# A change to a kernel

A Trainium2 kernel in raw Bass. Each change is traced through the code before it is run; then its result is given, and at the end why.

## The inputs

From the reference program:

~~~python
D_MODEL = 2048
BATCH = 1
SEQ = 256
DEPTH = 2
N_META = 16
N_A = DEPTH // 2
N_B = DEPTH - N_A
HG_KDIM = 128
HG_HEADS = D_MODEL // HG_KDIM
HG_FDIM = HG_HEADS * HG_KDIM
HG_VDIM = D_MODEL // HG_HEADS
CHUNK = 64
FOX_HEADS = 16
FOX_HDIM = D_MODEL // FOX_HEADS
Q_BLOCK = 128
EPS = 1e-6
MASK_VALUE = -1e30
DEPTH_2 = 1
D_MIX = D_MODEL
CONV_CH = D_MIX // 2
HEAD_DIM = 64
N_Q_HEADS = (D_MIX - CONV_CH) // HEAD_DIM
N_KV_HEADS = 2
GQA_GROUP = N_Q_HEADS // N_KV_HEADS
ATTN_CH = N_Q_HEADS * HEAD_DIM
KV_CH = N_KV_HEADS * HEAD_DIM
IN_COLS = 2 * CONV_CH + ATTN_CH + 2 * KV_CH
CONV_K = 31
WINDOW = 128
BLOCK = 128
ROT_DIM = HEAD_DIM // 4
ROPE_THETA = 500000.0
N_KEYS = 128
N_EXPERTS = N_KEYS * N_KEYS
PEER_HEADS = 8
PEER_KEY_DIM = 256
PEER_HALF = PEER_KEY_DIM // 2
PEER_TOPK = 16
PEER_CHUNK = 128
_drawn_inputs = setup_inputs
def setup_inputs(seed=0):
    out = dict(first_inputs(seed))
    for name, value in second_inputs(seed + 1).items():
        if name != "x":
            out[name + "_2"] = value
    return out
def setup_inputs(seed=0):
    import zlib
    import numpy as np
    out = dict(_drawn_inputs(seed))
    spreads = {}
    factors = {'gamma_lb': 3.989,
     'a_out_norm': 2.921,
     'kv_norm': 5.494,
     'fox_b_f': 3.08,
     'fox_k_norm': 7.097,
     'b_norm': 5.394,
     'b_q_norm': 7.122,
     'norm1_g_2': 9.299,
     'conv_ln_g_2': 28.96,
     'conv_ln_b_2': 30.04,
     'q_norm_g_2': 31.841,
     'k_norm_g_2': 32.836,
     'attn_sinks_2': 57.656,
     'norm2_g_2': 21.488,
     'b_in_2': 8.0,
     'conv_dw_b_2': 8.0}
    for name, (base, spread) in spreads.items():
        noise = np.random.default_rng([zlib.crc32(name.encode()), seed]).standard_normal(out[name].shape)
        drawn = base * np.exp(spread * noise) if base else spread * noise
        out[name] = __import__('jax').numpy.asarray(drawn.astype(out[name].dtype))
    for name, factor in factors.items():
        out[name] = (out[name] * factor).astype(out[name].dtype)
    return out
~~~

## The kernel

This version passes the check below. Parts that the changes do not touch are left out, as marked.

~~~python
from contextlib import ExitStack
import numpy as np
import concourse.bass as bass
from concourse import mybir
ALU = mybir.AluOpType
ACT = mybir.ActivationFunctionType
F32 = mybir.dt.float32
F32R = mybir.dt.float32r
BF16 = mybir.dt.bfloat16
U32 = mybir.dt.uint32
I32 = mybir.dt.int32
AX_X = mybir.AxisListType.X
P = 128
D = 2048
KT = D // P
META = 16
SEQ = 256
L = META + SEQ
# ... lines 19 to 24 left out
CONV_T = 8
# ... lines 26 to 31 left out
T_HGRN = 0
T_AOUT = T_HGRN + 4 * HEADS
T_KV = T_AOUT + KT
T_FORGET = T_KV + 2 * HEADS
T_QZ = T_FORGET + 1
T_BOUT = T_QZ + 2 * HEADS
T_CONV = T_BOUT + KT
CONV_AT = (0, 2, 4, 6, 10, 13, 16, 19)
T_SWK = T_CONV + 8
T_SWV = T_SWK + 1
Q_AT = (12, 15, 18, 21, 22, 23, 24, 25)
T_WOUT = T_CONV + 2 * CONV_T + 2 + len(Q_AT)
# ... lines 44 to 50 stand in the diff
N_UP = (SEG - EARLY, SEG)
UP_AT = (EARLY, 0)
# ... lines 53 to 56 left out
STEP = 8
N_ACT = 18
PARAMS = {}
# ... lines 60 to 67 left out
CONSTS = {}
# ... lines 69 to 79 left out
def constants():
    c = np.zeros((P, N_CONSTS), np.float32)
    def put(name, a):
        at, n = CONSTS[name]
# ... lines 84 to 90 left out
    for base in (0, HD):
# ... lines 92 to 114 left out
    k1, k2 = np.arange(META + P)[None, :], np.arange(L)[None, :]
# ... lines 116 to 125 left out
def static(v):
    return isinstance(v, int)
def need(eng, sem, value):
    if not static(value) or value > 0:
        eng.wait_ge(sem, value)
def within(i, n):
    return not static(i) or 0 <= i < n
class Chain:
    def __init__(self, eng, sem):
        self.eng, self.sem, self.base, self.n = eng, sem, 0, 0
    def link(self, ins):
        ins.then_inc(self.sem, 1)
        self.n += 1
        self.eng.wait_ge(self.sem, self.base + self.n)
# ... lines 140 to 149 left out
        self.base, self.n = total + (count - full - 1) * per, 0
# ... lines 151 to 154 left out
class Tile:
    def __init__(self, base, i, s, turn=4):
        self.q = (base + s) % 4
# ... lines 158 to 167 stand in the diff
def build(nc, hT_in, params_in, consts_in, masks_in, pos_in, keys_in, w_in, u_in, v_in, out):
    with ExitStack() as ctx:
        def sem(name):
            return ctx.enter_context(nc.semaphore(name))
        def tensor(stack, name, shape, dt=F32, **kw):
            return stack.enter_context(nc.sbuf_tensor(name, shape, dt, **kw))
# ... lines 174 to 177 left out
        e = Named()
        with ExitStack() as st:
# ... lines 180 to 185 stand in the diff
        raw = tensor(ctx, "raw", [P, 4, D])
        tensor(ctx, "gap", [P, P + 16])
# ... lines 188 to 195 stand in the diff
        bank = [ctx.enter_context(nc.psum_tensor(f"bank{i}", [P, 512], F32)) for i in range(4)]
        bank_pair = [ctx.enter_context(nc.psum_tensor(f"banks{i}", [P, 2, 512], F32)) for i in (4, 6)]
        bank += [pair[:, i, :] for pair in bank_pair for i in range(2)]
        g = Named()
        with ExitStack() as st:
            (g.qr, g.fr, g.vr, g.zr, g.qs, g.fg, g.kk, g.zs, g.sq_q, g.sq_f, g.sq_z, g.logf, g.cum, g.dmid, g.dlast,
             g.e_mid, g.e_nmid, g.e_cum, g.e_last, g.qi, g.ki, g.qe, g.ks, g.osq, g.lnv, g.rn, g.on, g.mm) = (
                tensor(st, "g_" + name, [P, L]) for name in ("qr", "fr", "vr", "zr", "qs", "fg", "kk", "zs", "sq_q",
                                                             "sq_f", "sq_z", "logf", "cum", "dmid", "dlast", "e_mid",
                                                             "e_nmid", "e_cum", "e_last", "qi", "ki", "qe", "ks",
                                                             "osq", "lnv", "rn", "on", "mm"))
# ... lines 207 to 216 left out
        with ExitStack() as st:
# ... lines 218 to 232 left out
            with ExitStack() as s2:
                (f.qr, f.qn, f.zr, f.zz, f.mm) = (
                    tensor(s2, "fq_" + name, [P, SEQ]) for name in ("qr", "qn", "zr", "zz", "mm"))
                f.qsq, f.zsig, f.qrn = sq2[:, 0, 0:SEQ], sq2[:, 1, 0:SEQ], root[:, 0:SEQ]
                f.vs = tensor(s2, "f_vs", [P, L])
                f.pr = tensor(s2, "f_pr", [P, MASK_F])
                f.pt = tensor(s2, "f_pt", [P, 4, P])
                f.v1 = tensor(s2, "f_v1", [P, P])
# ... lines 241 to 257 stand in the diff
            c.nsink = tensor(st, "c_nsink", [P, 16])
            c.eye = tensor(st, "c_eye", [P, P], BF16)
            c.band = tensor(st, "c_band", [P, MASK_S], BF16)
            c.cv = tensor(st, "c_cv", [P, CONV_T, SEQ])
            c.v = tensor(st, "c_v", [P, 2, P])
# ... lines 263 to 268 stand in the diff
        e.gates = tensor(ctx, "e_gates", [P, 3, SEQ, 2], BF16)
        e.iota = tensor(ctx, "e_iota", [P, SUBKEYS], BF16)
        SPREAD_BYTES = STEP * (SUBKEYS + 4 * SEG)
        with ExitStack() as st:
# ... lines 273 to 284 left out
        with ExitStack() as st:
# ... lines 286 to 299 left out
            r.cf = tensor(st, "r_cf", [P, 2, GROUPS * TOPK, 2], BF16)
# ... lines 301 to 307 stand in the diff
        def con(name, rows=P):
            at, n = CONSTS[name]
            return consts[0:rows, at:at + n]
        token_at = {nc.scalar: 0, nc.vector: 0, nc.gpsimd: 0}
        def lone(eng):
# ... lines 313 to 322 left out
        def at3(t, j, cols=slice(None)):
            return t[:, bass.ds(j, 1), cols]
# ... lines 325 to 333 left out
        w_lo_done = [sem("w_lo_done0"), sem("w_lo_done1")]
        halves_done = sem("halves_done")
        evacuated = sem("evacuated")
        x_hi_done = sem("x_hi_done")
        x_split = sem("x_split")
# ... lines 339 to 348 left out
        cols_all, cols_q = slice(0, L), slice(META, L)
        block = ctx.enter_context(nc.Block())
# ... lines 351 to 362 stand in the diff
            n = cols.stop - cols.start
            need(te, evacuated, t.n - 1 - skipped)
            ps = bank[t.q % 2][:, 0:n] if ps is None else ps
            for half in halves:
# ... lines 367 to 373 stand in the diff
                    te.matmul(ps, hi, x[0][:, kk, cols], start=(kk == 0), stop=False)
# ... lines 375 to 381 stand in the diff
                te.wait_ge(w_loaded[t.q], 16 * t.m + 16)
            ps = bank[t.q % 2][:, 0:n]
            for kk in pieces:
                last = te.matmul(ps, raw[:, t.q, kk * P:(kk + 1) * P], x[:, kk, 0:n], start=(kk == 0),
                                 stop=(kk == KT - 1))
                if kk % 8 == 7:
                    last.then_inc(halves_done, 1)
        def landed(eng, t):
            eng.wait_ge(halves_done, 2 * t.n + 2)
        def proj_ps(t, n):
            return bank[t.q % 2][:, 0:n]
        SUM = bank[2]
# ... lines 394 to 402 stand in the diff
            t = Tile(base, 0, tile)
# ... lines 404 to 406 left out
            for kk in kks:
                if kk % 8 == 0:
                    te.wait_ge(w_lo_done[kk // 8], t.k + 1)
                te.wait_ge(x_split, SPLITS[base] - KT + kk + 1)
                slot, k = (2 * t.q + kk // 8) % 4, kk % 8
# ... lines 412 to 415 left out
                if kk == 7 and tile == 0:
                    last.then_inc(halves_done, 1)
                if kk == KT - 1:
                    last.then_inc(halves_done, 1 + tile)
        SQ_BEFORE = {T_AOUT: 4, T_BOUT: 4 + 16, T_WOUT: 4 + 32}
        def out_tensor(te, ch, spec):
            base, x, cols, _, _, _ = spec
            n = cols.stop - cols.start
            if base not in FIRST:
                te.wait_ge(x_split, SPLITS[base])
# ... lines 426 to 434 left out
        def out_sum(te, base, n):
            te.wait_ge(sq_added, ADDED_BEFORE[base] + KT)
            te.wait_ge(root_done, {T_AOUT: 1, T_BOUT: 2, T_WOUT: 3}[base])
# ... lines 438 to 443 left out
        def out_scalar(act, ch, spec):
            base, _, cols, gain, y, _ = spec
            n = cols.stop - cols.start
            def body(i):
                for s in range(4):
                    j, t = out_steps(base, i, s)
                    if splits_next(base, j) and not split_before(base, j):
                        split_hi(act, t.next())
# ... lines 452 to 463 stand in the diff
                            .then_inc(sq_done, 1)
# ... lines 465 to 472 left out
        def out_vector(ve, ch, spec, halves):
            base, _, cols, gain, y, nroot = spec
            n = cols.stop - cols.start
            def body(i):
                for s in range(4):
                    j, t = out_steps(base, i, s)
                    if within(j - 1, KT):
                        ve.wait_ge(halves_done, 2 * t.n)
                        ve.tensor_tensor(at3(hT, j - 1, cols), one3(bank[(t.q + 3) % 4 % 2][:, 0:n]),
                                         at3(hT, j - 1, cols), ALU.add).then_inc(evacuated, 1)
# ... lines 483 to 489 stand in the diff
                                                ALU.mult, ALU.subtract).then_inc(x_split, 1)
                    if within(j - 1, KT):
# ... lines 492 to 496 left out
                            ins = ve.tensor_tensor(root[:, 0:n], root[:, 0:n], sq2[:, (s - 1) % 2, 0:n], ALU.add)
# ... lines 498 to 504 stand in the diff
        ROOT_AFTER = {T_AOUT: 2, T_BOUT: 3, T_WOUT: 4}
        def out_pool(po, ch, spec, halves):
# ... lines 507 to 538 left out
        def hgrn_tensor(te, ch):
# ... lines 540 to 547 left out
            def first_half(t, half):
                ps = bank[t.q % 2][:, 0:L]
                te.wait_ge(w_lo_done[half], t.k + 1)
                slot = (2 * t.q + half) % 4
                for k in range(8):
                    kk = half * 8 + k
                    te.wait_ge(x_split, kk + 1)
# ... lines 555 to 558 left out
                last.then_inc(halves_done, 1)
# ... lines 560 to 570 left out
            def body(h):
# ... lines 572 to 584 left out
                if within(p, HEADS):
# ... lines 586 to 589 left out
                    te.transpose(B_VT[0:META, 2 * P:3 * P], g.vr[:, 0:META], con("ident")).then_inc(vT_done, 1)
# ... lines 591 to 1142 left out
        def conv_tile(k, gate):
            return Tile(T_CONV + CONV_AT[k] + gate, 0, 0)
        def conv_gate(act, k):
            act.wait_ge(evacuated, conv_tile(k, 1).n + 1)
            need(act, hconv_done, k)
            act.activation(c.sg[:], c.gr[:], ACT.Sigmoid, bias=par("b_in", CONV_T + k)).then_inc(csig_done, 1)
        def conv_evac_a(ve, k):
            landed(ve, conv_tile(k, 0))
            ve.tensor_tensor(c.ar[:], proj_ps(conv_tile(k, 0), SEQ), rinv[:, 0:SEQ], ALU.mult).then_inc(evacuated, 1)
        def conv_evac_g(ve, k):
            landed(ve, conv_tile(k, 1))
            need(ve, csig_done, k)
            ve.tensor_tensor(c.gr[:], proj_ps(conv_tile(k, 1), SEQ), rinv[:, 0:SEQ], ALU.mult).then_inc(evacuated, 1)
        def conv_steps(ve, k, first, part=(0, 1)):
            j = k + 1
            if first:
# ... lines 1159 to 1161 left out
                ve.tensor_copy(c.wt[:, 0:TAPS], par("conv_w", (j - 1) * TAPS, TAPS)).then_inc(wt_set, 1)
# ... lines 1163 to 1171 left out
            if not first and 1 in part:
# ... lines 1173 to 1181 left out
                ve.tensor_tensor(at3(c.cv, j - 1), one3(c.acc[:]), one3(c.acc1[:]), ALU.add).then_inc(cv_done, 1)
# ... lines 1183 to 1194 left out
        def side_sum(po, j):
            po.wait_ge(side_products_done, j)
            for m, w in enumerate((4, 2, 1)):
                ins = po.tensor_tensor(c.side[:, 0:w, :], c.side[:, 0:w, :], c.side[:, w:2 * w, :], ALU.add)
                if w > 1:
                    ins.then_inc(side_step, 1)
                    po.wait_ge(side_step, 2 * (j - 1) + m + 1)
            ins.then_inc(side_done, 1)
# ... lines 1203 to 1215 left out
        half_p = (slice(0, HD), slice(HD, P))
        BLOCKS = (slice(0, P), slice(P, MASK_S))
        X_ORDER = (("att", 0), ("att", 1), ("att", 2), ("att", 3), ("att", 4), ("att", 5), ("conv", 0), ("conv", 2),
                   ("att", 6), ("conv", 4), ("conv", 6), ("att", 7))
        CONV_SPLIT_AT = {8: (0, 2), 9: (4, 6)}
# ... lines 1221 to 1227 stand in the diff
                    return at
        def q_tile(j):
            return Tile(T_CONV + Q_AT[j], 0, 0)
        def swa_sum(te, j):
# ... lines 1232 to 1235 left out
            te.matmul(PS_SUM, c.mask[:, MASK_S + P:TAB_S], c.qsq[:], start=True, stop=True).then_inc(S.q_sum, 1)
        def swa_rot(te, j):
            te.wait_ge(S.q_n, j + 1)
            te.matmul(PS_ROT, c.mask[:, MASK_S:MASK_S + P], c.qn[:], start=True, stop=True).then_inc(S.q_rot, 1)
# ... lines 1240 to 1251 left out
        def swa_transposes(te, j):
# ... lines 1253 to 1256 left out
            if j == FREE:
                te.wait_ge(S.rstd, 1)
            for hh in range(2):
                for n in range(3):
                    at = slice(n * P, (n + 1) * P)
                    last = te.transpose(PS_TR[:, hh, at], c.pr[:, hh, at], con("ident"))
            last.then_inc(S.tr, 1)
        def swa_out(te, j):
# ... lines 1265 to 1267 left out
            else:
                te.wait_ge(x_split, x_count("att", j - 1))
# ... lines 1270 to 1274 left out
        def wout_piece(te, tile, k0):
            t = Tile(T_WOUT, 0, tile)
            if k0 == 8:
                te.wait_ge(evacuated, t.n - 1)
                te.wait_ge(w_lo_done[0], t.k + 1)
                te.wait_ge(w_lo_done[1], t.k + 1)
# ... lines 1281 to 1287 stand in the diff
                last = te.matmul(ps, lo, xa[0][:, kk, 0:SEQ], start=False, stop=(kk == KT - 1))
            if k0 == KT - 2:
                last.then_inc(halves_done, 2)
        def conv_sums(te):
            te.wait_ge(cv_done, CONV_T)
# ... lines 1293 to 1295 left out
        def conv_squares(te):
            for m in range(2):
                te.wait_ge(S.csq, m + 1)
                for k in range(4 * m, 4 * m + 4):
# ... lines 1300 to 1309 stand in the diff
            te.wait_ge(xn1_done, KT // 2)
            project_conv(0, 0, range(0, 8))
            out_sum(te, T_BOUT, SEQ)
# ... lines 1313 to 1323 stand in the diff
            project_conv(IN_PRELUDE - 1, 0, range(8, 16))
            project_conv(IN_PRELUDE - 1, 1, range(0, 8))
# ... lines 1326 to 1374 left out
        def swa_scalar(act, ch):
# ... lines 1376 to 1395 stand in the diff
            for s in range(1, NQ + 2):
                j = s - 1
                if j < NQ:
                    act.wait_ge(evacuated, q_tile(j).n + 1)
                    need(act, S.q_sum, j)
                    need(act, S.q_n, j)
# ... lines 1402 to 1407 stand in the diff
                    need(act, S.o, j)
                    for hh in range(2):
                        last = act.activation(c.pt[:, hh, :], PS_TR[:, hh, :], ACT.Copy)
                    last.then_inc(S.trc, 1)
# ... lines 1412 to 1417 stand in the diff
                    for m in range(2):
                        act.activation(c.side[:, 4 * m:4 * m + 4, :], c.cv[:, 4 * m:4 * m + 4, :], ACT.Square)\
                            .then_inc(S.csq, 1)
                if s == FREE + 3:
                    act.wait_ge(S.scaled, 1)
                    for k in range(CONV_T):
                        ins = act.activation(c.side[:, k, :], c.cv[:, k, :], ACT.Sigmoid, bias=par("ln_b", k),
                                             scale=par("ln_g", k))
# ... lines 1426 to 1428 left out
                if s in CONV_SPLIT_AT:
                    for k in CONV_SPLIT_AT[s]:
                        act.wait_ge(S.cm, k // 2 + 1)
                        act.activation(xa[0][:, k:k + 2, 0:SEQ], c.cv[:, k:k + 2, :], ACT.Copy)\
                            .then_inc(x_hi_done, 2)
                if s in (5, 6):
                    split_hi(act, Tile(T_WOUT, 0, s - 5))
                if 0 <= j:
                    act.wait_ge(S.o, j + 1)
                    act.activation(xa[0][:, CONV_T + j, 0:SEQ], PS_O, ACT.Copy).then_inc(x_hi_done, 1)
# ... lines 1439 to 1449 left out
        def q_root(act, ch, j, with_conv):
# ... lines 1451 to 1455 left out
            act.activation(c.qrn[:], c.qrn[:], ACT.Exp, scale=-0.5).then_inc(S.q_rn, 1)
            if with_conv:
                act.activation(c.rstd[:], c.rstd[:], ACT.Exp, scale=-0.5).then_inc(S.rstd, 1)
        def swa_vector(ve, ch):
            def lo_att(j):
                ve.wait_ge(x_hi_done, x_count("att", j))
                ve.tensor_tensor(xa[1][:, CONV_T + j, 0:SEQ], PS_O, xa[0][:, CONV_T + j, 0:SEQ].bitcast(F32),
                                 ALU.subtract).then_inc(x_split, 1)
            def lo_conv(k):
                ve.wait_ge(x_hi_done, x_count("conv", k))
                ve.tensor_tensor(xa[1][:, k:k + 2, 0:SEQ], c.cv[:, k:k + 2, :],
                                 xa[0][:, k:k + 2, 0:SEQ].bitcast(F32), ALU.subtract).then_inc(x_split, 2)
# ... lines 1468 to 1486 left out
            ve.tensor_scalar(c.half[:], c.t1[:], 0.5, None, ALU.mult).then_inc(S.table, 1)
# ... lines 1488 to 1490 left out
            ve.tensor_scalar(c.nsink[:], par("sinks", 0, 16), -1.0, None, ALU.mult)
            ch.link(ve.tensor_scalar(c.wt[:, TAPS:TAPS + 1], par("swq_g"), HD ** -0.5, None, ALU.mult))
# ... lines 1493 to 1501 stand in the diff
            conv_steps(ve, IN_PRELUDE - 2, False)
            ve.wait_ge(S.table, 2)
            ch.link(ve.tensor_tensor(c.cos[:], c.cos[:], c.cos[:], ALU.mult))
            ch.link(ve.tensor_scalar(c.cos[:], c.cos[:], -2.0, 1.0, ALU.mult, ALU.add))
            landed(ve, Tile(T_SWV, 0, 0))
            ve.tensor_tensor(c.vr[:], proj_ps(Tile(T_SWV, 0, 0), SEQ), rinv[:, 0:SEQ], ALU.mult).then_inc(evacuated, 1)
            ve.wait_ge(S.k_rn, 1)
# ... lines 1509 to 1514 stand in the diff
            conv_steps(ve, IN_PRELUDE - 1, True)
            for s in range(1, NQ + 2):
                j = s - 1
                k = IN_PRELUDE - 1 + s
# ... lines 1519 to 1540 left out
                if s == FREE + 1:
                    ve.wait_ge(S.mean, 1)
                    ve.scalar_tensor_tensor(c.cv[:], one3(PS_MEAN).broadcast_to([P, CONV_T, SEQ]),
                                            -1.0 / (CONV_T * P), c.cv[:], ALU.mult, ALU.add).then_inc(S.cen, 1)
                j = s - 1
                if j < NQ:
                    ve.wait_ge(S.q_rn, j + 1)
                    need(ve, S.q_rot, j)
                    ve.scalar_tensor_tensor(c.qn[:], c.q1[:], c.wt[:, TAPS:TAPS + 1], c.qrn[:], ALU.mult, ALU.mult)\
                        .then_inc(S.q_n, 1)
# ... lines 1551 to 1556 stand in the diff
                    conv_evac_g(ve, k)
                if s in CONV_SPLIT_AT:
# ... lines 1559 to 1571 left out
                if s == FREE + 2:
                    ve.wait_ge(S.rstd, 1)
# ... lines 1574 to 1578 left out
        def both(ap, j):
            return ap.rearrange("p (h n) -> p h n", h=2)[:, :, j:j + 1].broadcast_to([P, 2, 2])
        def rotary(ve, ch, src, dst, done):
            ve.tensor_tensor(dst[:], src[:], c.cos[:], ALU.mult)
# ... lines 1583 to 1593 stand in the diff
        B_SUB = (bank[3], bank[4])
        R_BANKS = (0, 1, 5, 6)
# ... lines 1596 to 1605 left out
        def route_tensor(te, ch):
            te.wait_ge(evacuated, T_PEERQ)
# ... lines 1608 to 1626 left out
        def keep(act, t, h, p):
# ... lines 1628 to 1630 left out
            act.activation(at3(e.coef, u), one3(e.hid[:, UP_KEPT[p] % 2, :]), ACT.Gelu).then_inc(kept, 1)
        def route_scalar(act, ch):
# ... lines 1633 to 1645 left out
            act.activation(e.gate[:], e.gate[:], ACT.Exp).then_inc(R.soft, 1)
        def route_vector(ve, ch):
# ... lines 1648 to 1715 left out
            ve.wait_ge(w_lo_done[0], T_PEERQ + 1 - NATIVE)
# ... lines 1717 to 1739 left out
        def top8(ve, ch, src, val, idx, tile=None):
            work = r.work[:, :, 0:src(0).shape[1]]
# ... lines 1742 to 1750 left out
        def next8(ve, ch, width, val, idx):
            work = r.work[:, :, 0:width]
# ... lines 1753 to 1768 left out
        STEPS = SEQ // STEP
# ... lines 1770 to 1777 left out
        def slots_scalar(act, ch):
# ... lines 1779 to 1783 left out
            act.activation(e.slot_gate, bank[4][:, 0:SEQ], ACT.Copy).then_inc(slots_in, 1)
# ... lines 1785 to 1789 left out
        STATIC_UP = 32
# ... lines 1791 to 1800 stand in the diff
            end = STATIC_UP if N_UP[g_] == STATIC_UP else STATIC_UP - 1
            plan, hid, act, gated = [], 0, 0, 0
            for j in range(end + 1):
# ... lines 1804 to 1815 left out
                rest = range(gated, j if j == end else gated)
# ... lines 1817 to 1820 left out
        def spread_step(te, g_, q):
            b, at = q % 2, q + g_ * STEPS
            te.wait_ge(cols_set, at + 1)
# ... lines 1824 to 1831 left out
        def up_project(te, t, ps):
            for half in range(2):
                te.wait_ge(w_lo_done[half], t.k + 1)
                slot = (2 * t.q + half) % 4
# ... lines 1836 to 1841 left out
                last.then_inc(halves_done, 1)
# ... lines 1843 to 1861 left out
        def spread_in_of(act, g_, q):
            first = EARLY if g_ == 0 else 0
            if g_ == 0:
                act.wait_ge(multiplied, q + 1)
            else:
                act.wait_ge(spread, q + g_ * STEPS + 1)
            act.activation(e.coef[:, first:SEG, q * STEP:(q + 1) * STEP],
                           S_BANKS[q % 2][:].rearrange("p (c e) -> p e c", c=STEP)[:, first:SEG, :], ACT.Copy)\
                .then_inc(spread_in, 1)
        def multiply_kept(ve, q):
            ve.wait_ge(spread, q + 1)
            if q == 0:
                ve.wait_ge(kept, EARLY)
            now = e.coef[:, 0:EARLY, q * STEP:(q + 1) * STEP]
            ve.tensor_tensor(now, S_BANKS[q % 2][:].rearrange("p (c e) -> p e c", c=STEP)[:, 0:EARLY, :], now,
                             ALU.mult).then_inc(multiplied, 1)
# ... lines 1878 to 1881 left out
        def first_hi(act, g_):
            act.wait_ge(coef_done, UP_BEFORE[g_] + 1)
            act.activation(e.coef_first[:], e.coef[:, 0, :], ACT.Copy).then_inc(coef_hi_done, 1)
# ... lines 1885 to 1888 left out
        def up_scalar(act, ch, g_):
            for j, (_, _, acts, _) in enumerate(up_plan(g_)):
# ... lines 1891 to 1894 left out
                if j < STATIC_UP and (g_ or j >= UP_FIRST[0]):
# ... lines 1896 to 1905 stand in the diff
                for s in range(4):
                    j, t = 4 * i + s, Tile(T_U[g_], i, s)
                    if within(j, N_UP[g_]):
                        split_hi(act, t.next())
# ... lines 1910 to 1919 left out
        def operands(ve, g_, q):
            b, at = q % 2, q + g_ * STEPS
# ... lines 1922 to 1927 left out
            ve.wait_ge(one_set, at + 1)
# ... lines 1929 to 1950 left out
        def hidden(ve, g_, j):
            t = Tile(T_U[g_], j // 4, j % 4)
            landed(ve, t)
            need(ve, gelu_done, j - 1 + UP_BEFORE[g_])
            ve.tensor_tensor(e.hid[:, j % 2, :], up_ps(t.q), rinv[:, 0:SEQ], ALU.mult).then_inc(evacuated, 1)
        def gated(ve, g_, j):
            ve.wait_ge(gelu_done, j + 1 + UP_BEFORE[g_])
            k = UP_AT[g_] + j
            ve.tensor_tensor(at3(e.coef, k), one3(e.act[:, j % N_ACT, :]), at3(e.coef, k), ALU.mult)\
# ... lines 1960 to 1967 stand in the diff
                for q in steps_of(g_, 0):
                    operands(ve, g_, q)
                flush(ve, g_ - 1)
# ... lines 1971 to 1984 stand in the diff
                    gated(ve, g_, k)
# ... lines 1986 to 1993 stand in the diff
                for k in rest:
# ... lines 1995 to 1997 left out
            def body(i):
                for s in range(4):
                    j, t = 4 * i + s, Tile(T_U[g_], i, s)
                    ve.wait_ge(halves_done, 2 * t.n)
# ... lines 2002 to 2018 left out
        def down_tensor(te, ch, g_):
            te.wait_ge(evacuated, T_V[g_] - g_ * SEG - 1)
            te.wait_ge(spread_in, STEPS * (g_ + 1))
            def body(i):
                for s in range(4):
# ... lines 2024 to 2028 left out
                    for half in range(2):
                        te.wait_ge(w_lo_done[half], t.k + 1)
                        slot = (2 * t.q + half) % 4
# ... lines 2032 to 2043 left out
                        if not (final and g_ == SEGS - 1):
                            last.then_inc(halves_done, 1)
            ch.run(body, 0, SEG // 4 - 1, 1)
        def down_scalar(act, ch, g_):
            def coef_hi(j, b):
                act.activation(one3(e.coef_hi[:, b, :]), at3(e.coef, j), ACT.Copy).then_inc(coef_hi_done, 1)
            act.wait_ge(coef_done, UP_BEFORE[g_] + N_UP[g_])
            def body(i):
                for s in range(4):
# ... lines 2053 to 2055 left out
                    if within(j + 1, SEG):
                        act.wait_ge(halves_done, 2 * t.n)
# ... lines 2058 to 2080 left out
        def flush(ve, g_):
            ve.wait_ge(halves_done, 2 * (T_V[g_] + SEG))
# ... lines 2083 to 2145 left out
        def _(act):
# ... lines 2147 to 2157 left out
            act.wait_ge(x_split, SPLITS[T_WOUT])
# ... lines 2159 to 2195 left out
def kernel(**inputs):
# ... lines 2197 to 2199 left out
    def cols(v):
# ... lines 2201 to 2218 left out
    first = [x for h in range(PEER_HEADS)
             for x in (pq[2 * h], u[4 * h], pq[2 * h + 1], u[4 * h + 1], u[4 * h + 2], u[4 * h + 3])]
# ... lines 2221 to 2227 stand in the diff
        np.stack(mixer), tiles(wo2),
        np.stack(first)])
    assert w_all.shape[0] == TILES
    pk = np.zeros((P, N_PARAMS), np.float32)
    def put(name, v):
        at, n = PARAMS[name]
# ... lines 2234 to 2268 left out
~~~

## The check

Each version is built for the chip and then run in the instruction-level simulator with its race detector on. The run must end, and the outputs must be finite and agree with the reference within bounds. A version can fail by a data race, a semaphore race, a deadlock, NaN or inf, wrong values, a read of memory that it has not written, or a refusal by the build. The simulator fills memory that was never written with NaN and refuses most reads of bytes that still belong to an earlier tile.

## Change 1, to the kernel above

~~~diff
--- before.py
+++ after.py
@@ -44,7 +44,8 @@
 T_PEERQ = T_WOUT + KT
 EARLY = 32
 TILES = T_PEERQ + 2 * PEER_HEADS + EARLY
-NATIVE = T_WOUT - T_CONV
+SPLIT_AT = (3, 5, 7, 8, 9, 11, 12, 14, 15, 17, 18, 20, 21)
+NATIVE = T_WOUT - T_CONV - len(SPLIT_AT)
 SUBKEYS = 128
 SEGS = 2
 SEG = SUBKEYS // SEGS
@@ -158,10 +159,18 @@
         self.m = i * (turn // 4) + (base + s) // 4
         self.n = 4 * self.m + self.q
         self.k = self.n - (NATIVE if base >= T_WOUT else 0)
+        self.w, self.free = self.q % 2, None
+        if T_CONV <= base < T_WOUT and base - T_CONV in SPLIT_AT:
+            at = SPLIT_AT.index(base - T_CONV)
+            self.k, self.w = T_CONV + at, at % 2
+            self.free = T_CONV + SPLIT_AT[at - 2] if at > 1 else T_CONV - 1 - at
+        if base == T_WOUT and static(i) and 4 * i + s < 2:
+            self.free = T_CONV + SPLIT_AT[4 * i + s - 2]
     def next(self):
         t = Tile.__new__(Tile)
-        t.k = T_CONV if static(self.n) and self.n == T_WOUT - 1 else self.k + 1
+        t.k = self.k + 1
         t.q = (self.q + 1) % 4
+        t.w, t.free = t.q % 2, None
         t.m = self.m + (self.q == 3)
         t.n = self.n + 1
         return t
@@ -180,6 +189,8 @@
             e.hid = tensor(st, "e_hid", [P, 2, SEQ])
         with ExitStack() as st:
             e.coef_hi = tensor(st, "e_coef_hi", [P, 2, SEQ], F32R)
+        with ExitStack() as st:
+            e.rest = tensor(st, "e_rest", [P, 2, SEQ])
         sq2 = tensor(ctx, "sq2", [P, 2, L])
         with ExitStack() as st:
             wlo = tensor(st, "wlo", [P, 4, D], F32R)
@@ -188,8 +199,6 @@
         token = tensor(ctx, "token", [P, 24])
         whi = tensor(ctx, "whi", [P, 4, D // 2], F32R)
         hT = tensor(ctx, "hT", [P, KT, L])
-        with ExitStack() as st:
-            xn1 = tensor(st, "xn1", [P, KT, SEQ])
         xb = (tensor(ctx, "xb_hi", [P, KT, L], F32R), tensor(ctx, "xb_lo", [P, KT, L], F32R))
         innermost = ExitStack()
         xa = (tensor(innermost, "xa_hi", [P, KT, L], F32R), tensor(innermost, "xa_lo", [P, KT, L], F32R))
@@ -241,17 +250,19 @@
                 f.pm = tensor(s2, "f_pm", [P, 3, P])
         c = Named()
         with ExitStack() as st:
-            (c.gr, c.ar, c.sg, c.kr, c.vr, c.v1, c.k1, c.qr, c.q1, c.qsq, c.qrn, c.qn, c.qf, c.t1,
-             c.half, c.cos, c.sin, c.rstd, c.ksq, c.krn) = (
-                tensor(st, "c_" + name, [P, SEQ]) for name in ("gr", "ar", "sg", "kr", "vr", "v1", "k1",
+            (c.gr, c.ar, c.sg, c.vr, c.v1, c.k1, c.qr, c.q1, c.qsq, c.qrn, c.qn, c.qf, c.t1,
+             c.half, c.cos, c.sin, c.rstd) = (
+                tensor(st, "c_" + name, [P, SEQ]) for name in ("gr", "ar", "sg", "vr", "v1", "k1",
                                                                "qr", "q1", "qsq", "qrn", "qn", "qf", "t1",
-                                                               "half", "cos", "sin", "rstd", "ksq", "krn"))
+                                                               "half", "cos", "sin", "rstd"))
             c.hc = tensor(st, "c_hc", [P, SEQ + TAPS - 1])
             c.acc = tensor(st, "c_acc", [P, SEQ])
             c.acc1 = tensor(st, "c_acc1", [P, SEQ])
             c.side = tensor(st, "c_side", [P, 8, SEQ])
             c.kn = tensor(st, "c_kn", [P, SEQ])
             c.kf = tensor(st, "c_kf", [P, SEQ])
+            with ExitStack() as s2:
+                (c.kr, c.ksq, c.krn) = (tensor(s2, "c_" + name, [P, SEQ]) for name in ("kr", "ksq", "krn"))
             c.pr = tensor(st, "c_pr", [P, 2, MASK_S])
             c.pt = tensor(st, "c_pt", [P, 2, MASK_S])
             c.wt = tensor(st, "c_wt", [P, TAPS + 1])
@@ -263,6 +274,7 @@
             c.mask = tensor(st, "c_mask", [P, TAB_S])
             c.stat = tensor(st, "c_stat", [P, 2, 16])
             c.posi = tensor(st, "c_posi", [P, SEQ], I32)
+            xn1 = tensor(st, "xn1", [P, KT, SEQ])
         innermost.close()
         e.slots = tensor(ctx, "e_slots", [P, 2, SEQ, 2], BF16)
         e.slot_gate = root[:, 0:SEQ]
@@ -301,7 +313,6 @@
             r.oh = tensor(st, "r_oh", [P, GROUPS * TOPK, TOPK], BF16)
             r.st = tensor(st, "r_st", [P, 2, GROUPS * PEER_HEADS])
             r.vals = tensor(st, "r_vals", [P, GROUPS, SLOTS])
-            e.rest = r.work
         def par(name, j=0, n=1, rows=P):
             at = PARAMS[name][0]
             return params[0:rows, bass.ds(at + j, n)]
@@ -351,12 +362,14 @@
         def split_hi(act, t):
             act.wait_ge(w_loaded[t.q], 16 * t.m + 16)
             for half in range(2):
-                need(act, halves_done, 2 * t.n + half - 3 if not static(t.n) or t.n not in RESUMED else 2 * T_CONV)
-                act.activation(whi[:, (2 * t.q + half) % 4, :], raw[:, t.q, half * 1024:(half + 1) * 1024],
+                need(act, halves_done, 2 * t.n + half - 3 if t.free is None else 2 * t.free + half + 1)
+                act.activation(whi[:, 2 * t.w + half, :], raw[:, t.q, half * 1024:(half + 1) * 1024],
                                ACT.Copy).then_inc(w_hi_done, 1)
-        def split_lo(eng, t, half):
+        def split_lo(eng, t, half, in_turn=False):
+            if in_turn:
+                eng.wait_ge(w_lo_done[half], t.k)
             eng.wait_ge(w_hi_done, 2 * t.k + half + 1)
-            slot, at = (2 * t.q + half) % 4, slice(half * 1024, (half + 1) * 1024)
+            slot, at = 2 * t.w + half, slice(half * 1024, (half + 1) * 1024)
             eng.tensor_tensor(wlo[:, t.q, at], raw[:, t.q, at], whi[:, slot, :].bitcast(F32),
                               ALU.subtract).then_inc(w_lo_done[half], 1)
         def project(te, t, x, cols, skipped=0, ps=None, halves=(0, 1)):
@@ -367,7 +380,7 @@
                 te.wait_ge(w_lo_done[half], t.k + 1)
                 if static(t.n) and t.n in FIRST:
                     te.wait_ge(x_split, SPLITS[t.n] - (8 if half == 0 else 0))
-                slot = (2 * t.q + half) % 4
+                slot = 2 * t.w + half
                 for k in range(8):
                     kk = half * 8 + k
                     hi, lo = whi[:, slot, k * P:(k + 1) * P], wlo[:, t.q, kk * P:(kk + 1) * P]
@@ -375,7 +388,6 @@
                     te.matmul(ps, hi, x[1][:, kk, cols], start=False, stop=False)
                     last = te.matmul(ps, lo, x[0][:, kk, cols], start=False, stop=(kk == KT - 1))
                 last.then_inc(halves_done, 1)
-        RESUMED = (T_WOUT, T_WOUT + 1)
         def project_fp32(te, t, x, n, pieces=range(KT)):
             if pieces[0] == 0:
                 te.wait_ge(evacuated, t.n - 1)
@@ -394,9 +406,9 @@
         def out_steps(base, i, s):
             j = 4 * i + s
             return j, Tile(base, i, s)
-        OUT = ((T_AOUT, xb, cols_all, "kv_norm", xa, 1), (T_BOUT, xa, cols_q, "norm1", xn1, 3),
+        OUT = ((T_AOUT, xb, cols_all, "kv_norm", xa, 1), (T_BOUT, xa, cols_q, "norm1", xb, 3),
                (T_WOUT, xa, cols_q, "norm2", xb, 4))
-        SPLITS = {T_HGRN: 16, T_AOUT: 32, T_KV: 48, T_QZ: 64, T_BOUT: 80, T_WOUT: 96, T_PEERQ: 112}
+        SPLITS = {T_HGRN: 16, T_AOUT: 32, T_KV: 48, T_QZ: 64, T_BOUT: 80, T_CONV: 96, T_WOUT: 112, T_PEERQ: 128}
         FIRST = (T_AOUT, T_KV, T_QZ, T_BOUT, T_PEERQ)
         def out_piece(te, base, tile, kks):
             x, n = (xb, L) if base == T_AOUT else (xa, SEQ)
@@ -452,12 +464,11 @@
                     if within(j - 1, KT):
                         act.wait_ge(evacuated, t.n)
                         lone(act)
+                        act.activation(at3(y[0], j - 1, slice(0, n)), at3(hT, j - 1, cols), ACT.Copy,
+                                       scale=par(gain, j - 1)).then_inc(x_hi_done, 1)
                         if base == T_BOUT:
-                            act.activation(at3(y, j - 1), at3(hT, j - 1, cols), ACT.Copy, scale=par(gain, j - 1))\
+                            act.activation(at3(xn1, j - 1), at3(hT, j - 1, cols), ACT.Copy, scale=par(gain, j - 1))\
                                 .then_inc(xn1_done, 1)
-                        else:
-                            act.activation(at3(y[0], j - 1, slice(0, n)), at3(hT, j - 1, cols), ACT.Copy,
-                                           scale=par(gain, j - 1)).then_inc(x_hi_done, 1)
                         need(act, sq_added, ADDED_BEFORE[base] + j - 2)
                         lone(act)
                         act.activation(one3(sq2[:, (s - 1) % 2, 0:n]), at3(hT, j - 1, cols), ACT.Square)\
@@ -483,7 +494,7 @@
                     if splits_next(base, j) and not split_before(base, j):
                         for half in halves:
                             split_lo(ve, t.next(), half)
-                    if within(j - 1, KT) and base != T_BOUT:
+                    if within(j - 1, KT):
                         ve.wait_ge(x_hi_done, SPLITS[base] + j)
                         ve.scalar_tensor_tensor(at3(y[1], j - 1, slice(0, n)), at3(hT, j - 1, cols),
                                                 par(gain, j - 1), at3(y[0], j - 1, slice(0, n)).bitcast(F32),
@@ -498,7 +509,7 @@
                         ins.then_inc(sq_added, 1)
                     if static(j) and j == KT:
                         break
-            ve.wait_ge(w_lo_done[0], base + 1 if base < T_WOUT else T_CONV + 2)
+            ve.wait_ge(w_lo_done[0], base + 1 if base < T_WOUT else T_WOUT + 2 - NATIVE)
             ch.run(body, 1, 3, 2)
             ve.wait_ge(root_done, ROOT_AFTER[base])
             ve.reciprocal(rinv[:, 0:n], root[:, 0:n]).then_inc(rinv_done, 1)
@@ -1221,7 +1232,7 @@
         IN_PRELUDE = 5
         FREE = CONV_T - IN_PRELUDE + 1
         def x_count(kind, k):
-            at = SPLITS[T_BOUT]
+            at = SPLITS[T_CONV]
             for what in X_ORDER:
                 at += 2 if what[0] == "conv" else 1
                 if what == (kind, k):
@@ -1281,7 +1292,7 @@
             te.wait_ge(x_split, x_count("att", k0 - 7) if k0 >= 8 else x_count("conv", k0))
             ps = bank[t.q % 2][:, 0:SEQ]
             for kk in (k0, k0 + 1):
-                slot, k = (2 * t.q + kk // 8) % 4, kk % 8
+                slot, k = 2 * t.w + kk // 8, kk % 8
                 hi, lo = whi[:, slot, k * P:(k + 1) * P], wlo[:, t.q, kk * P:(kk + 1) * P]
                 te.matmul(ps, hi, xa[0][:, kk, 0:SEQ], start=(kk == 8), stop=False)
                 te.matmul(ps, hi, xa[1][:, kk, 0:SEQ], start=False, stop=False)
@@ -1300,10 +1311,15 @@
                     last = te.matmul(PS_VAR, con("ones"), c.side[:, k, :], start=(k == 0), stop=(k == CONV_T - 1))
             last.then_inc(S.var, 1)
         def swa_tensor(te, ch):
+            def project_any(t, pieces):
+                if t.free is None:
+                    project_fp32(te, t, xn1, SEQ, pieces)
+                else:
+                    project(te, t, xb, slice(0, SEQ), halves=range(pieces[0] // 8, pieces[-1] // 8 + 1))
             def project_q(j, pieces):
-                project_fp32(te, q_tile(j), xn1, SEQ, pieces)
+                project_any(q_tile(j), pieces)
             def project_conv(k, gate, pieces=range(KT)):
-                project_fp32(te, conv_tile(k, gate), xn1, SEQ, pieces)
+                project_any(conv_tile(k, gate), pieces)
             def wout_pieces(*which):
                 for tile, k0 in which:
                     wout_piece(te, tile, k0)
@@ -1313,11 +1329,12 @@
             te.wait_ge(xn1_done, KT)
             project_conv(0, 0, range(8, 16))
             project_conv(0, 1)
+            te.wait_ge(x_split, SPLITS[T_CONV])
             for k in range(1, IN_PRELUDE - 1):
                 project_conv(k, 0)
                 project_conv(k, 1)
-            project_fp32(te, Tile(T_SWK, 0, 0), xn1, SEQ)
-            project_fp32(te, Tile(T_SWV, 0, 0), xn1, SEQ)
+            project_any(Tile(T_SWK, 0, 0), range(KT))
+            project_any(Tile(T_SWV, 0, 0), range(KT))
             project_conv(IN_PRELUDE - 1, 0, range(0, 8))
             te.wait_ge(S.k_bias, 1)
             te.matmul(PS_SUM, c.mask[:, MASK_S + P:TAB_S], c.ksq[:], start=True, stop=True).then_inc(S.k_sum, 1)
@@ -1376,20 +1393,30 @@
             act.wait_ge(S.table, 1)
             act.activation(c.sin[:], c.t1[:], ACT.Sin)
             act.activation(c.cos[:], c.half[:], ACT.Sin).then_inc(S.table, 1)
+            split_hi(act, conv_tile(1, 1))
             for k in range(IN_PRELUDE - 1):
+                if k == IN_PRELUDE - 2:
+                    split_hi(act, Tile(T_SWV, 0, 0))
                 conv_gate(act, k)
                 side_products(act, k + 1)
+                if k < IN_PRELUDE - 3:
+                    split_hi(act, conv_tile(k + 2, 1))
+                if k == IN_PRELUDE - 3:
+                    split_hi(act, Tile(T_SWK, 0, 0))
             act.wait_ge(evacuated, T_SWK + 1)
             act.activation(c.ksq[:], c.kr[:], ACT.Square, bias=par("b_in", 24))
             act.activation(c.k1[:], c.kr[:], ACT.Identity, bias=par("b_in", 24)).then_inc(S.k_bias, 1)
+            split_hi(act, conv_tile(IN_PRELUDE - 1, 1))
             act.wait_ge(evacuated, T_SWV + 1)
             act.activation(c.v1[:], c.vr[:], ACT.Identity, bias=par("b_in", 25)).then_inc(S.v_bias, 1)
+            split_hi(act, q_tile(0))
             root_tables(act)
             act.wait_ge(S.k_sum, 1)
             ch.link(act.activation(c.krn[:], PS_SUM, ACT.Ln, bias=con("eps"), scale=1.0 / HD))
             act.activation(c.krn[:], c.krn[:], ACT.Exp, scale=-0.5).then_inc(S.k_rn, 1)
             conv_gate(act, IN_PRELUDE - 1)
             root_tables(act)
+            split_hi(act, conv_tile(IN_PRELUDE, 1))
             side_products(act, IN_PRELUDE)
             act.wait_ge(S.v_tr, 1)
             act.activation(c.v[:], PS_V.rearrange("p (a b) -> p a b", a=2), ACT.Copy).then_inc(S.v_copy, 1)
@@ -1402,6 +1429,8 @@
                     act.activation(c.qsq[:], c.qr[:], ACT.Square, bias=par("b_in", 16 + j))
                     act.activation(c.q1[:], c.qr[:], ACT.Identity, bias=par("b_in", 16 + j)).then_inc(S.q_bias, 1)
                     q_root(act, ch, j, s == FREE + 2)
+                if s < FREE:
+                    split_hi(act, q_tile(s))
                 j = s - 2
                 if 0 <= j:
                     act.wait_ge(S.tr, j + 1)
@@ -1412,6 +1441,8 @@
                 if s < FREE:
                     conv_gate(act, IN_PRELUDE - 1 + s)
                     root_tables(act)
+                    if s < FREE - 1:
+                        split_hi(act, conv_tile(IN_PRELUDE + s, 1))
                 if s == FREE + 1:
                     act.wait_ge(S.cen, 1)
                     act.wait_ge(acc1_done, CONV_T)
@@ -1493,9 +1524,13 @@
             ve.wait_ge(rinv_done, 2)
             for k in range(IN_PRELUDE - 1):
                 conv_evac_a(ve, k)
+                if k == IN_PRELUDE - 2:
+                    split_lo(ve, Tile(T_SWK, 0, 0), 0, in_turn=True)
                 if k > 0:
                     conv_steps(ve, k - 1, False)
                 conv_evac_g(ve, k)
+                if k == IN_PRELUDE - 2:
+                    split_lo(ve, Tile(T_SWV, 0, 0), 0, in_turn=True)
                 conv_steps(ve, k, True)
             landed(ve, Tile(T_SWK, 0, 0))
             ve.tensor_tensor(c.kr[:], proj_ps(Tile(T_SWK, 0, 0), SEQ), rinv[:, 0:SEQ], ALU.mult).then_inc(evacuated, 1)
@@ -1509,6 +1544,7 @@
             ve.scalar_tensor_tensor(c.kn[:], c.k1[:], par("swk_g"), c.krn[:], ALU.mult, ALU.mult)\
                 .then_inc(S.k_n, 1)
             conv_evac_a(ve, IN_PRELUDE - 1)
+            split_lo(ve, q_tile(0), 0, in_turn=True)
             ve.wait_ge(S.k_rot, 1)
             rotary(ve, ch, c.kn, c.kf, S.k_f)
             conv_evac_g(ve, IN_PRELUDE - 1)
@@ -1551,6 +1587,8 @@
                     ve.wait_ge(S.q_rot, j + 1)
                     need(ve, S.sc, j)
                     rotary(ve, ch, c.qn, c.qf, S.q_f)
+                if s < FREE:
+                    split_lo(ve, q_tile(s), 0, in_turn=True)
                 if s == FREE:
                     conv_steps(ve, k - 1, False, (1,))
                 if s < FREE:
@@ -1583,11 +1621,26 @@
             ch.link(ve.tensor_tensor(c.t1[:], PS_ROT, c.sin[:], ALU.mult))
             ve.tensor_tensor(dst[:], dst[:], c.t1[:], ALU.add).then_inc(done, 1)
         def swa_pool(po, ch):
-            for k in range(CONV_T):
+            def both(t):
+                split_lo(po, t, 0, in_turn=True)
+                split_lo(po, t, 1)
+            both(conv_tile(1, 1))
+            for k in range(IN_PRELUDE - 2):
                 side_sum(po, k + 1)
+                if k < IN_PRELUDE - 3:
+                    both(conv_tile(k + 2, 1))
+            split_lo(po, Tile(T_SWK, 0, 0), 1)
+            split_lo(po, Tile(T_SWV, 0, 0), 1)
+            side_sum(po, IN_PRELUDE - 1)
+            both(conv_tile(IN_PRELUDE - 1, 1))
+            split_lo(po, q_tile(0), 1)
+            for k in range(IN_PRELUDE, CONV_T):
+                side_sum(po, k)
+                both(conv_tile(k, 1))
+                split_lo(po, q_tile(k - IN_PRELUDE + 1), 1)
+            side_sum(po, CONV_T)
             for tile in range(2):
-                for half in range(2):
-                    split_lo(po, Tile(T_WOUT, 0, tile), half)
+                both(Tile(T_WOUT, 0, tile))
         R = Named()
         (R.sub, R.top, R.soft) = (
             sem("r_" + name) for name in ("sub", "top", "soft"))
@@ -1791,10 +1844,9 @@
         def up_ps(q):
             return bank[U_BANKS[q % 4]][:, 0:SEQ]
         UP_FIRST = (3, 0)
-        HIDDEN_FIRST = 2
         def steps_of(g_, j):
             k = j - UP_FIRST[g_]
-            upto = lambda k: min((8 * k + (0, 4)[g_]) // 5, STEPS)
+            upto = lambda k: min((8 * k + 4) // 5, STEPS)
             return range(upto(k), upto(k + 1)) if k >= 0 else ()
         def up_plan(g_):
             last = max(j for j in range(STATIC_UP) if steps_of(g_, j))
@@ -1896,10 +1948,10 @@
                     split_hi(act, Tile(T_U[g_], j // 4, j % 4).next())
                 if j == 0 and g_:
                     act.wait_ge(coef_split, SEG * g_)
-                for q in steps_of(g_, j - 1):
-                    spread_in_of(act, g_, q)
                 for k in acts:
                     gelu(act, g_, k)
+                for q in steps_of(g_, j):
+                    spread_in_of(act, g_, q)
             if N_UP[g_] == STATIC_UP:
                 return
             def body(i):
@@ -1960,8 +2012,6 @@
                 .then_inc(coef_done, 1)
         def up_vector(ve, ch, g_):
             if g_ == 0:
-                for k in range(HIDDEN_FIRST):
-                    hidden(ve, g_, k)
                 gate_parts(ve, ch)
                 ve.wait_ge(w_lo_done[1], T_U[0] + UP_FIRST[0] + 1 - NATIVE)
             else:
@@ -1971,14 +2021,14 @@
             last = max(j for j in range(STATIC_UP) if steps_of(g_, j))
             for j, (gates, hids, _, rest) in enumerate(up_plan(g_)):
                 steps = steps_of(g_, j)
+                if g_ == 0:
+                    for q in steps_of(g_, j - 1):
+                        multiply_kept(ve, q)
                 if j or g_ == 0:
                     for q in steps[:1]:
                         operands(ve, g_, q)
                 if j < STATIC_UP and (g_ or j >= UP_FIRST[0]):
                     both_lo(ve, Tile(T_U[g_], j // 4, j % 4).next())
-                if g_ == 0:
-                    for q in steps_of(g_, j - 1):
-                        multiply_kept(ve, q)
                 if j == last + 1:
                     ve.wait_ge(spread_in, STEPS * (g_ + 1))
                 for k in gates:
@@ -1986,8 +2036,7 @@
                 if j == N_UP[g_]:
                     first_lo(ve, g_)
                 for k in hids:
-                    if g_ or k >= HIDDEN_FIRST:
-                        hidden(ve, g_, k)
+                    hidden(ve, g_, k)
                 if j or g_ == 0:
                     for q in steps[1:]:
                         operands(ve, g_, q)
@@ -2221,7 +2270,7 @@
     ct, kvt2, qt = interleave(tiles(w2[:, :C]), tiles(w2[:, C:2 * C])), tiles(w2[:, 3 * C:]), tiles(q_w)
     at = {**{x + i: ct[2 * k + i] for k, x in enumerate(CONV_AT) for i in range(2)},
           **{T_SWK - T_CONV + i: kvt2[i] for i in range(2)}, **{x: qt[j] for j, x in enumerate(Q_AT)}}
-    mixer = [at[i] for i in range(NATIVE)]
+    mixer = [at[i] for i in range(T_WOUT - T_CONV)]
     w_all = np.concatenate([
         interleave(w_a[:16], w_a[16:32], w_a[32:48], w_a[48:]), tiles(a["a_w_out"][0]),
         interleave(kvt[:16], kvt[16:]), tiles(forget), interleave(bt[:16], bt[16:]), tiles(a["b_w_out"][0]),
~~~

### Trace

1. Hunks in order.
   - `SPLIT_AT` is new, and `NATIVE` drops by its length.
   - `Tile` gains `w` and `free`, and `next` loses its special case.
   - `e.rest` moves to a stack beside `e.hid`.
   - `xn1` leaves the space under `xb` for the end of the `c` stack. `kr`, `ksq` and `krn` move under `c.pr`.
   - `split_hi`, `split_lo`, `project` and `wout_piece` take slot `2 * t.w + half`.
   - `OUT` gives T_BOUT the destination `xb`. `SPLITS` is renumbered, and `x_count` starts at `SPLITS[T_CONV]`.
   - `out_scalar` and `out_vector` write the xb halves for T_BOUT.
   - The swa engines gain splits.
   - The up phase reorders `multiply_kept`, `spread_in_of` and `hidden`. `mixer` gets an explicit length.

2. Numbers. 2·8+2+8 gives T_WOUT = T_CONV+26. `SPLIT_AT` has 13 entries, so NATIVE = 13. They are gates 1-3 (3, 5, 7), SWK 8, SWV 9, gate 4 (11), q0 (12), gate 5 (14), q1 (15), gate 6 (17), q2 (18), gate 7 (20) and q3 (21). Their k runs from T_CONV to T_CONV+12. T_WOUT then has k = T_WOUT−13 = T_CONV+13, so the count has no gap. `mixer` has 26 entries, the old NATIVE.

3. Does a split overwrite a live `whi` slot? With 16 heads T_CONV is 161.
   - Entry 0 (tile 164) has w=0 and `free` = 160, whose q=0 gives w=0. Entry 1 (tile 166) has w=1 and `free` = 159, q=3, w=1.
   - In the middle, entry 6 (tile 173) waits for entry 4 (tile 170), same parity.
   - At the end, tile 187 has q=3, w=1 and frees on `SPLIT_AT[-2]`, entry 11, w=1. Tile 188 has w=0 and frees on entry 12.
   - Tile 189 has `free` None and waits for 2·189+half−3 = 375+half, which is tile 187's half.
   
   `2 * t.free + half + 1` is met only after the matmuls of that half, and those follow `w_lo_done`, so the subtracts that read `whi` are finished too. This holds.

4. Does `wlo[:, t.q]` collide? Its last split user is tile n−4 or an older one. For entry 8 (176) that is 172, entry 5, while the wait is on entry 6. For entry 10 (179) it is 175, entry 7, with a wait on entry 8. For entry 12 (182) it is 178, entry 9, with a wait on entry 10. `halves_done` climbs in tile order, so each wait covers the older user.

5. ACT order against k: entry 0 before the loop, 1 after k=0, 2 after k=1, 3 after k=2, 4 at the start of k=3, then 5, 6 and 7. The next loop gives 8, 9 (s=1), 10, 11 (s=2) and 12 (s=3). T_WOUT follows at s=5 and 6. Thus `w_hi_done` numbers agree with `2 * t.k + half + 1`.

6. Can two engines increment `w_lo_done` out of order? Half 1 is Pool alone: 0, 1, 2, 3, 4, 5, 6, then 7/8, 9/10, 11/12. Half 0 alternates between Pool and VectorE, and every one has `in_turn=True`, waiting for `t.k`. Pool's first half 1 needs `w_hi_done`, which follows tile 160's matmuls and so all earlier increments. No semaphore race shows.

7. Is there a cycle?
   - At k=3 ACT splits SWV after tile 168. That tile needs Pool's entry 2, which follows `side_sum(po, 2)`, fed by ACT at k=1.
   - VectorE's SWK half 0 needs ACT's split after k=2, which needs only evacuations already made. Its SWV half follows `conv_evac_g(ve, 3)`, so tile 168 has landed.
   - Pool finishes side 3 before it blocks on SWK and SWV, so VectorE's step for side 3 can go on.
   - Entry 5 frees on SWK and entry 6 on SWV. Both have landed.
   - At s=1, q1 frees on q0, already evacuated. Gate 6 frees on gate 5 after `conv_gate`. The later trips repeat this.
   
   The TensorE loop lines are left out, as is the place of the later `side_products`. The printed waits form no cycle.

8. `project_any` with `range(0, 8)` gives `halves` = range(0,1), `range(8, 16)` gives range(1,2), and `range(KT)` both. `start` is only at kk=0, and each half increments `halves_done` once, as the fp32 path does. The operands are the F32R pairs already used elsewhere.

9. Who writes `xb` before it is read? T_BOUT's ACT copies write `y[0]` and VectorE writes `y[1]`, with `x_split` from 81 to 96. TensorE waits for `SPLITS[T_CONV]` = 96 before conv 1; conv 0 reads `xn1` under `xn1_done`. `x_hi_done` is also 96, so `lo_att` and `lo_conv` count from 96 to 112, equal to `SPLITS[T_WOUT]`; T_WOUT's sixteen outputs bring 128. Earlier readers of `xb` on the PE are projections ahead of T_BOUT, whose matmuls complete in program order according to the Trainium skill's TensorE page; the writes wait for a T_BOUT evacuation.

10. `xn1` now lies over memory that the `g` and `f` phases may use. Its first write follows `act.wait_ge(evacuated, t.n)` for a T_BOUT tile, whose product consumed all of fox's outputs. Over the `c` stack it overlaps nothing in the same stack. The DMAs that fill `c.mask` and `c.posi` are left out.

11. `kr`, `ksq` and `krn` take 3 KiB, as `pr` does with MASK_S = 384. Scores need `S.k_f`, after `krn`'s last read in `c.kn`, so `pr` comes later. Three 1 KiB tensors leave the stack's sum and 16 KiB enters. The fixed sizes of params and consts are left out, so the total cannot be formed.

12. `e.rest` now shares bytes with `e.hid`. `gate_parts` runs before any `hidden` in group 0, because the HIDDEN_FIRST calls are gone. The older readers are the `keep` activations. The former early `hidden(ve, 0, 0)` wrote the same bytes at that place with no wait on `gelu_done`, so an earlier VectorE wait has to cover those reads. The body of `gate_parts` is left out.

13. Up loop. ACT at j now waits for steps of j, which in group 0 needs `multiplied` from the start of VectorE's j+1. VectorE's j needs only ACT's split and gelus of j, both ahead of that wait. At j=3, `upto` goes 0 to 2; the last is j=22, where upto(20)=32. At j=23 the multiplications precede `ve.wait_ge(spread_in, 32)`. Group 1 has `operands` at j=0 before the loop. No circle appears.

14. The riskiest new access is the split overwriting `whi` and in-place weight storage; `2 * t.free + half + 1` closes it. Space and the hidden overlap of `xn1` remain the uncertain parts. The forecast is a pass.

Verdict before the run: it passes the check (chance of passing: 77 in 100).

### Result

The version passed the check. It also gave the right result on a Trainium2 chip.

## Why change 1 passed

A near version failed with a semaphore race:

~~~text
SemaphoreRace: DVE (I-17801) increments semaphore 113:w_lo_done0 from 164 to 165 and is not ordered after PE (I-3883)'s wait for it >= 164, which can be met by Pool (I-21489) (incremented it to 164) and also by this update: on hardware the wait may pass after either.
~~~

From that version to this one:

~~~diff
--- before.py
+++ after.py
@@ -366,5 +366,7 @@
                 act.activation(whi[:, 2 * t.w + half, :], raw[:, t.q, half * 1024:(half + 1) * 1024],
                                ACT.Copy).then_inc(w_hi_done, 1)
-        def split_lo(eng, t, half):
+        def split_lo(eng, t, half, in_turn=False):
+            if in_turn:
+                eng.wait_ge(w_lo_done[half], t.k)
             eng.wait_ge(w_hi_done, 2 * t.k + half + 1)
             slot, at = 2 * t.w + half, slice(half * 1024, (half + 1) * 1024)
@@ -1524,10 +1526,10 @@
                 conv_evac_a(ve, k)
                 if k == IN_PRELUDE - 2:
-                    split_lo(ve, Tile(T_SWK, 0, 0), 0)
+                    split_lo(ve, Tile(T_SWK, 0, 0), 0, in_turn=True)
                 if k > 0:
                     conv_steps(ve, k - 1, False)
                 conv_evac_g(ve, k)
                 if k == IN_PRELUDE - 2:
-                    split_lo(ve, Tile(T_SWV, 0, 0), 0)
+                    split_lo(ve, Tile(T_SWV, 0, 0), 0, in_turn=True)
                 conv_steps(ve, k, True)
             landed(ve, Tile(T_SWK, 0, 0))
@@ -1543,5 +1545,5 @@
                 .then_inc(S.k_n, 1)
             conv_evac_a(ve, IN_PRELUDE - 1)
-            split_lo(ve, q_tile(0), 0)
+            split_lo(ve, q_tile(0), 0, in_turn=True)
             ve.wait_ge(S.k_rot, 1)
             rotary(ve, ch, c.kn, c.kf, S.k_f)
@@ -1587,5 +1589,5 @@
                     rotary(ve, ch, c.qn, c.qf, S.q_f)
                 if s < FREE:
-                    split_lo(ve, q_tile(s), 0)
+                    split_lo(ve, q_tile(s), 0, in_turn=True)
                 if s == FREE:
                     conv_steps(ve, k - 1, False, (1,))
@@ -1621,5 +1623,5 @@
         def swa_pool(po, ch):
             def both(t):
-                split_lo(po, t, 0)
+                split_lo(po, t, 0, in_turn=True)
                 split_lo(po, t, 1)
             both(conv_tile(1, 1))
@@ -1639,6 +1641,5 @@
             side_sum(po, CONV_T)
             for tile in range(2):
-                for half in range(2):
-                    split_lo(po, Tile(T_WOUT, 0, tile), half)
+                both(Tile(T_WOUT, 0, tile))
         R = Named()
         (R.sub, R.top, R.soft) = (
~~~

The place most open to a break is `w_lo_done[0]`, which Pool and VectorE both raise. The near version's message fits SWK. With 16 heads `T_CONV` is 161, so gate 3 has k = 163 and SWK has k = 164. TensorE's `te.wait_ge(w_lo_done[half], t.k + 1)` for gate 3 asks for 164. Pool's `both(conv_tile(3, 1))` was to bring that value, and DVE's SWK split was to bring 165.

Without `in_turn`, DVE waited only for `w_hi_done` at 2·164+1 = 329. ACT's copies set that, and they wait for no Pool split of gate 3. DVE could therefore add its one first, and 164 would no longer prove that gate 3's `wlo` half was written.

Now `eng.wait_ge(w_lo_done[half], t.k)` holds DVE until 164 has come from Pool. Only then does DVE go to 165. The rule, from the message, is that a wait must not be open to an update that nothing orders after it or after the increments it counts. That PE (I-3883) is gate 3's matmul wait is likely: the message prints values, not tiles. Wrong products from the near version on a chip were not run.

The trace in hindsight. The forecast was right. Step 6 decided it: "every one has `in_turn=True`, waiting for `t.k`" closes the near version's race.

Step 7 is false where SWK's split "needs only evacuations already made": ACT reaches it after `conv_gate(act, 2)`, which also has `need(act, hconv_done, k)` with k = 2, and VectorE itself waits for Pool at 164. Step 13 is false where VectorE's j "needs only ACT's split and gelus of j": `operands` waits for `one_set`, `hidden` for landed halves, and j = 23 for `spread_in` at 32.

Steps 7, 10, 11 and 12 rested partly on left-out lines: TensorE's loop, the table loads, the space total, `gate_parts`. The result settles those doubts for this build, including the `e.rest` overlap and the space.

To carry over. When a change lets a second engine raise a counting semaphore, check that each increment is ordered after every wait that does not count it, or after the increments that wait counts, as by first waiting for the count its predecessor leaves, so that no wait can be met by the wrong engine's update.
